# A change to a kernel

A Trainium2 kernel in Tile. Each change is traced through the code before it is run; then its result is given, and at the end why.

## The inputs

From the reference program:

~~~python
D_MODEL = 1024
BATCH = 1
SEQ = 256
DEPTH = 2
FOX_HEADS = 8
FOX_HEAD_DIM = 64
FOX_WIDTH = FOX_HEADS * FOX_HEAD_DIM
MLA_HEADS = 8
MLA_NOPE_DIM = 64
MLA_ROPE_DIM = 32
MLA_V_DIM = 64
MLA_WIDTH = MLA_HEADS * MLA_V_DIM
D_MIX = FOX_WIDTH + MLA_WIDTH
Q_LORA_RANK = 256
KV_LORA_RANK = 128
ROPE_THETA = 10000.0
IN_WIDTH = 3 * FOX_WIDTH + FOX_HEADS + Q_LORA_RANK + KV_LORA_RANK + MLA_ROPE_DIM
Q_BLOCK = 128
N_GROUPS = 8
EXPERTS_PER_GROUP = 4
N_EXPERTS = N_GROUPS * EXPERTS_PER_GROUP
TOP_K_IN_GROUP = 2
D_EXPERT = 256
EXPERT_BLOCK = 128
NORM_EPS = 1e-6
CONV_CH = D_MODEL // 2
CONV_WIDTH = 31
DIFF_QK_DIM = 64
DIFF_V_DIM = 2 * DIFF_QK_DIM
DIFF_HEADS = D_MODEL // 256
MOBA_HEAD_DIM = 64
MOBA_HEADS = D_MODEL // 128
MOBA_BLOCK = 256
MOBA_TOPK = 3
MOBA_Q_CHUNK = 32
ATTN_Q_BLOCK = 128
D_FF = 4 * D_MODEL
N_BRANCHES = 3
LN_EPS = 1e-5
NEG = -1e30
DEEPNORM_ALPHA = (2.0 * DEPTH) ** 0.25
DEEPNORM_BETA = (8.0 * DEPTH) ** -0.25
COLS_CONV = 2 * CONV_CH
def setup_inputs(seed=0):
    out = dict(first_inputs(seed))
    for name, value in second_inputs(seed + 1).items():
        if name != "x":
            out[name + "_2"] = value
    return out
def setup_inputs(seed=0):
    import zlib
    import numpy as np
    out = dict(_drawn_inputs(seed))
    spreads = {}
    factors = {'q_norm': 4.126,
     'final_norm': 2.898,
     'b_gate_2': 8.0,
     'conv_b_2': 8.0,
     'conv_ln_g_2': 44.344,
     'conv_ln_b_2': 46.475,
     'lam_q1_2': 8.0,
     'lam_k1_2': 8.0,
     'lam_q2_2': 64.0,
     'lam_k2_2': 64.0,
     'diff_subln_g_2': 50.204,
     'b_ff1_2': 7.959,
     'b_ff2_2': 2.894}
    for name, (base, spread) in spreads.items():
        noise = np.random.default_rng([zlib.crc32(name.encode()), seed]).standard_normal(out[name].shape)
        drawn = base * np.exp(spread * noise) if base else spread * noise
        out[name] = __import__('jax').numpy.asarray(drawn.astype(out[name].dtype))
    for name, factor in factors.items():
        out[name] = (out[name] * factor).astype(out[name].dtype)
    return out
~~~

## The kernel

This version passes the check below. Parts that the changes do not touch are left out, as marked.

~~~python
import math
from contextlib import ExitStack
import concourse.bass as bass
import concourse.tile as tile
from concourse import mybir
F32 = mybir.dt.float32
F32R = mybir.dt.float32r
BF16 = mybir.dt.bfloat16
I32 = mybir.dt.int32
AF = mybir.ActivationFunctionType
ALU = mybir.AluOpType
AX = mybir.AxisListType
PSUM = bass.MemoryType.PSUM
P = 128
S = 256
NT = 2
D = 1024
# ... lines 18 to 29 stand in the diff
C_ID, C_MASK, C_TRI, C_COS, C_SIN, C_IOTA, C_GM, C_INVF, C_ONE = 0, 128, 256, 384, 640, 896, 968, 976, 992
C_W = 1120
class Ctx:
    def __init__(self, tc, es, na):
# ... lines 34 to 36 left out
        self.es = es
        self.const = es.enter_context(tc.tile_pool(name="const", bufs=1))
        self.ring = es.enter_context(tc.tile_pool(name="ring", bufs=na))
# ... lines 40 to 42 left out
        self.stage = None
        self.flip = 0
        self.fifo = []
        self.filler = []
        self.fill_n = 0
    def pa(self, shape=(P, 512), dt=F32):
        return self._ps("a", shape, dt)
    def pb(self, shape=(P, 512), dt=F32):
        return self._ps("b", shape, dt)
# ... lines 52 to 54 left out
    def t(self, pool, shape, dt=F32, tag="", bufs=None):
        self.n += 1
        return pool.tile(list(shape), dt, tag=tag, name=f"{tag}_{self.n}", bufs=bufs)
    def prefetch(self, items):
        self.fifo += [self._load(src, n) for src, n in items]
    def load(self, src, n):
        return self.fifo.pop(0) if self.fifo else self._load(src, n)
# ... lines 62 to 76 left out
    def split_w(self, w, n, after=()):
        wh = self.t(self.stage, [P, 512], F32R, "wh")
        wl = self.t(self.stage, [P, 512], F32R, "wl")
        with ExitStack() as es:
# ... lines 81 to 88 stand in the diff
            self.filler.pop(0)()
    def mm3(self, out, lh, ll, rh, rl, start, stop):
        mm = self.nc.tensor.matmul
        mm(out, lh, rh, start=start, stop=False, skip_group_check=True)
        mm(out, lh, rl, start=False, stop=False, skip_group_check=True)
        mm(out, ll, rh, start=False, stop=stop, skip_group_check=True)
    def proj_T(self, chunks, xh, xl, nk, tag="a", after=()):
        out = [self._ps(tag, (P, 2, S), F32) for _ in range(2)]
        kc = nk // len(chunks)
        for k in range(nk):
            w = chunks[k // kc]
            o = (k % kc) * 512
            wh, wl = self.split_w(w[:, o:o + 512], 512, after if k >= N_EARLY else ())
            for f in range(4):
                self.mm3(out[f // 2][:, f % 2, :], wh[:, f * P:(f + 1) * P], wl[:, f * P:(f + 1) * P],
                         xh[:, k, :], xl[:, k, :], start=(k == 0 and f % 2 == 0), stop=(k == nk - 1))
        return out
    def proj_N(self, chunks, xh, xl, nk, n=512):
        out = [self.pa() for _ in range(NT)]
        kc = nk // len(chunks)
        for k in range(nk):
            w = chunks[k // kc]
            o = (k % kc) * n
            wh, wl = self.split_w(w[:, o:o + n], n)
            for t in range(NT):
                ts = slice(t * P, (t + 1) * P)
                self.mm3(out[t][:, 0:n], xh[:, k, ts], xl[:, k, ts], wh[:, 0:n], wl[:, 0:n],
                         start=(k == 0), stop=(k == nk - 1))
        return out
    def proj_rows(self, acc, chunk, k0, nkc, xh, xl, nk, late=True):
        def one(t, kk, dh, wh, wl):
            k, ts = k0 + kk, slice(t * P, (t + 1) * P)
            self.mm3(acc[t][dh], xh(k)[:, ts], xl(k)[:, ts], wh, wl, start=(k == 0), stop=(k == nk - 1))
        ws = []
        for kk in range(nkc):
            for dh in range(2):
                o = kk * D + dh * 512
                wh, wl = self.split_w(chunk[:, o:o + 512], 512)
                if late and k0 + nkc == nk:
                    ws.append((kk, dh, wh, wl))
                else:
                    for t in range(NT):
                        one(t, kk, dh, wh, wl)
        for t in range(NT):
            for w in sorted(ws, key=lambda w_: w_[1]):
                one(t, *w)
# ... lines 135 to 156 left out
    def copy(self, out, in_, scale=None):
        self.flip ^= 1
        if self.flip:
            if scale is None:
                self.nc.scalar.activation(out, in_, AF.Copy)
            else:
                self.nc.scalar.activation(out, in_, AF.Copy, scale=scale)
        else:
            if scale is None:
                self.nc.vector.tensor_copy(out, in_)
            else:
                self.nc.vector.tensor_scalar(out, in_, scale, None, op0=ALU.mult)
    def transposes(self, dst, srcs):
        for d, s in zip(dst, srcs):
            self.nc.tensor.transpose(d, s, self.ident[0:s.shape[0], 0:s.shape[0]])
    def scores(self, q, k, extra=None):
        mm = self.nc.tensor.matmul
        s = self.pb()
        for qt in range(2):
# ... lines 176 to 182 left out
            mm(d, self.identb, self.maskb, start=False, stop=True, skip_group_check=True)
        return s
    def softmax(self, pool, s, sums):
        e = self.t(pool, [P, 3 * P], F32, "e", bufs=4)
        nm = self.t(pool, [P, 2], F32, "nm")
# ... lines 188 to 193 stand in the diff
        pt = self.pb()
        self.transposes([pt[:, i * P:(i + 1) * P] for i in range(3)],
                        [e[:, i * P:(i + 1) * P] for i in range(3)])
        et = self.t(pool, [P, 3 * P], F32, "et")
        self.copy(et, pt[:, 0:3 * P])
        return et
    def pv(self, outs, et, v, first):
        mm = self.nc.tensor.matmul
# ... lines 202 to 204 left out
def bc(ap, shape):
    return ap.to_broadcast(list(shape))
# ... lines 207 to 211 left out
    c.ident = cs[:, C_ID:C_ID + P]
    c.tri = cs[:, C_TRI:C_TRI + P]
    c.ones = cs[:, C_ONE:C_ONE + P]
# ... lines 215 to 222 left out
def hilo_T(c, pool, xn, xh, xl, gain, bias=None):
    nc = c.nc
    for k2 in range(4):
        pt = c.pb((P, 2, S))
        for t in range(NT):
            c.transposes([pt[:, j, t * P:(t + 1) * P] for j in range(2)],
                         [xn[:, t, 2 * k2 + j::8] for j in range(2)])
        for j in range(2):
            k = 2 * k2 + j
            if bias is None:
                nc.scalar.activation(xh[:, k, :], pt[:, j, :], AF.Copy, scale=gain[:, k:k + 1])
                nc.vector.scalar_tensor_tensor(xl[:, k, :], pt[:, j, :], gain[:, k:k + 1],
                                               xh.bitcast(F32)[:, k, :], op0=ALU.mult, op1=ALU.subtract)
            else:
                f = c.t(pool, [P, S], F32, "hlf")
                nc.scalar.activation(f, pt[:, j, :], AF.Identity, scale=gain[:, k:k + 1], bias=bias[:, k:k + 1])
                nc.vector.tensor_copy(xh[:, k, :], f)
                nc.vector.tensor_tensor(xl[:, k, :], f, xh.bitcast(F32)[:, k, :], op=ALU.subtract)
def layer_norm_stats(c, pool, acc, res, y):
    nc = c.nc
    v = nc.vector
    nm = [c.t(pool, [P, 1], F32, "lnm") for _ in range(NT)]
    r = [c.t(pool, [P, 1], F32, "lnr") for _ in range(NT)]
    halves = [slice(dh * 512, (dh + 1) * 512) for dh in range(2)]
    sm = c.t(pool, [P, 2], F32, "lns")
    for dh, ds_ in enumerate(halves):
        v.scalar_tensor_tensor(y[:, 0, ds_], acc[0][dh], 1.0, res[:, 0, ds_], op0=ALU.mult, op1=ALU.add,
                               accum_out=sm[:, dh:dh + 1])
# ... lines 251 to 257 stand in the diff
        v.bn_stats(st[:, dh, :], y[:, 1, ds_])
    mv = c.t(pool, [P, 2], F32, "bnmv")
    v.bn_aggr(mv, st)
# ... lines 261 to 272 stand in the diff
    lam_init = 0.8 - 0.6 * math.exp(-0.3 * l)
    NV = 4 + 4 + 4 + 1 + 24 + 32
    rows1 = c.t(lp, [P, P], F32, "rows1")
    rows2 = c.t(lp, [P, P], F32, "rows2")
# ... lines 277 to 299 left out
        pt = c.pb()
# ... lines 301 to 316 left out
def second_layer(c, l, A, V, nxt, xin, xh, xl, last_out):
    nc, tc = c.nc, c.tc
    v, s, g, te = nc.vector, nc.scalar, nc.gpsimd, nc.tensor
    mm = te.matmul
    W = A["w_in_2"][l]
# ... lines 322 to 327 left out
    col, cw, bg, sg_g, nlam = (V[n] for n in ("col", "cw", "bg", "sg_g", "nlam"))
    mh, ml = xh, xl
    with ExitStack() as e2:
        ap_ = e2.enter_context(tc.tile_pool(name=f"ap{l}", bufs=1))
        wk = e2.enter_context(tc.tile_pool(name=f"wk{l}", bufs=2))
        c.stage = e2.enter_context(tc.tile_pool(name=f"st{l}", bufs=N_STAGE2))
        yT = {}
        def rope_proj(col0, scale, tag):
            out = c.t(ap_, [P, 4, S], F32, tag)
            raw = c.t(ap_, [P, 4, S], F32, "raw")
            rot = c.t(ap_, [P, 4, S], F32, "rot")
            pp = c.proj_T(wcols8(col0, W), xh, xl, NK)
            cos = c.cosq if scale else c.cos
            sin = c.sinq if scale else c.sin
            for b in range(2):
                s.activation(raw[:, 2 * b:2 * b + 2, :], pp[b], AF.Copy)
                v.tensor_tensor(out[:, 2 * b:2 * b + 2, :], pp[b], bc(cos.unsqueeze(1), (P, 2, S)), op=ALU.mult)
            for q in range(4):
                nc.scalar.dma_start(rot[32 * q:32 * q + 32], raw[32 * (q ^ 1):32 * (q ^ 1) + 32])
            v.tensor_tensor(rot, rot, bc(sin.unsqueeze(1), (P, 4, S)), op=ALU.mult)
            v.tensor_tensor(out, out, rot, op=ALU.add)
            return out
# ... lines 350 to 377 left out
        pg = c.proj_T(wcols8(512, W), xh, xl, NK)
# ... lines 379 to 384 left out
        def tap(f, w_):
            def emit():
                if w_ == 0:
                    s.activation(co[:, f, :], hc[:, f, 0:S], AF.Identity, scale=cw[:, 0, f:f + 1],
                                 bias=col("conv_b_2", f))
                else:
# ... lines 391 to 401 stand in the diff
        dv = v_proj(2048, "dv")
        don = c.t(ap_, [P, NT, 512], F32, "don")
        yT[1] = (c.t(ap_, [P, 4, S], F32R, "odh"), c.t(ap_, [P, 4, S], F32R, "odl"))
        for hp in range(2):
            op = c.pb((P, 2, NT, P))
# ... lines 407 to 439 left out
        for hg in range(2):
# ... lines 441 to 451 left out
            v.reciprocal(mr, sums)
            v.tensor_tensor(mon[:, :, 256 * hg:256 * hg + 256].rearrange("p t (h d) -> p t h d", h=4), mo,
# ... lines 454 to 459 stand in the diff
                s.activation(gt[:, 4 * i + f, :], pg[f // 2][:, f % 2, :], AF.Tanh, scale=0.5,
                             bias=bg[:, 4 * i + f:4 * i + f + 1])
        c.fill(len(c.filler))
# ... lines 463 to 516 left out
        acc = [[c.pa() for _ in range(2)] for _ in range(NT)]
        for cc in range(4):
            w = c.load(A["w_o_2"][l][cc * 256:(cc + 1) * 256, :].rearrange("(k p) f -> p k f", p=P), 2048)
            c.proj_rows(acc, w, 2 * cc, 2, lambda k: mh[:, k, :], lambda k: ml[:, k, :], 8)
    with ExitStack() as e2:
        ap_ = e2.enter_context(tc.tile_pool(name=f"fp{l}", bufs=1))
        wk = e2.enter_context(tc.tile_pool(name=f"fw{l}", bufs=2))
        c.stage = e2.enter_context(tc.tile_pool(name=f"fs{l}", bufs=N_STAGE2))
# ... lines 525 to 530 left out
        after = layer_norm_hat(c, wk, acc, xin, y)
        hilo_T(c, wk, y, xh, xl, *V["ln1"])
        def ff1(f4, after=()):
# ... lines 534 to 555 left out
        acc = [[c.pa() for _ in range(2)] for _ in range(NT)]
# ... lines 557 to 576 left out
        yn = c.t(ap_, [P, NT, D], F32, "yn")
        if last_out is None:
            after = layer_norm_hat(c, wk, acc, y, yn)
            hilo_T(c, wk, yn, xh, xl, *V["ln2"])
            def residual():
                for t in range(NT):
                    v.tensor_tensor(xin[:, t, :], yn[:, t, :], g2, op=ALU.mult)
# ... lines 584 to 590 stand in the diff
                    z = yn[:, t, ds_]
                    v.scalar_tensor_tensor(z, z, nm[t], g2[:, ds_], op0=ALU.add, op1=ALU.mult)
                    v.scalar_tensor_tensor(z, z, r[t], b2_[:, ds_], op0=ALU.mult, op1=ALU.add)
                    nc.sync.dma_start(last_out[t * P:(t + 1) * P, ds_], z)
# ... lines 595 to 601 left out
def second_block(c, A, h, ss, out):
    nc, tc = c.nc, c.tc
# ... lines 604 to 609 stand in the diff
            wk = e2.enter_context(tc.tile_pool(name="fnw", bufs=2))
            gcol = c.t(wk, [P, 8], F32, "fng", bufs=1)
            nc.scalar.dma_start(gcol, A["final_norm"].rearrange("(p k) -> p k", k=8))
            grow = c.t(wk, [P, D], F32, "fnr", bufs=1)
            nc.scalar.dma_start(grow, A["final_norm"].partition_broadcast(P))
            v.tensor_scalar(grow, grow, ALPHA, None, op0=ALU.mult)
            r = rstd_of(c, wk, ss)
            for t in range(NT):
                v.tensor_scalar(h[:, t, :], h[:, t, :], r[:, t:t + 1], None, op0=ALU.mult)
            hilo_T(c, wk, h, xh, xl, gcol)
# ... lines 620 to 627 stand in the diff
def const_array():
# ... lines 629 to 662 left out
    hi = 3.1415925
    cosF = c.t(c.const, [P, NT, 32], F32, "cosF")
    sinF = c.t(c.const, [P, NT, 32], F32, "sinF")
# ... lines 666 to 669 left out
    r2 = c.t(pool, [P, NT, 16], F32, "angr2")
# ... lines 671 to 673 left out
    v.tensor_tensor(r2, r2, m, op=ALU.add)
# ... lines 675 to 678 left out
def first_mixer(c, l, A, h, ss, xh, xl, vecs, qp, kp):
    nc, tc = c.nc, c.tc
    v, s, g = nc.vector, nc.scalar, nc.gpsimd
    mm = nc.tensor.matmul
    W = A["w_in"][l]
    Wr = W.rearrange("(p k) f -> p k f", k=8)
    def wc(col, n=512):
        return [c.load(Wr[:, 4 * kk:4 * kk + 4, col:col + n], 4 * n) for kk in range(2)]
# ... lines 687 to 709 stand in the diff
            for t in range(NT):
                junk = c.t(wk, [P, 256], BF16, "ljunk", bufs=1)
                s.activation(junk[:, 0:n], cp[:, t, c0:c0 + n], AF.Square, accum_out=sq[:, t:t + 1])
# ... lines 713 to 722 left out
            for k in range(nk):
                s.activation(oh[:, k, :], pt[:, k, :], AF.Copy, scale=gain[:, k:k + 1])
                v.scalar_tensor_tensor(ol[:, k, :], pt[:, k, :], gain[:, k:k + 1], oh.bitcast(F32)[:, k, :],
                                       op0=ALU.mult, op1=ALU.subtract)
# ... lines 727 to 732 stand in the diff
        kx = cp[:, :, 392:424]
        v.tensor_tensor(kr[:, :, 64:96], kx, c.cosF, op=ALU.mult)
        v.tensor_tensor(rt[:, :, 0:16], kx[:, :, 16:32], c.sinF[:, :, 0:16], op=ALU.mult)
# ... lines 736 to 742 stand in the diff
                wh, wl = c.split_w(w[:, k * 768 + c0:k * 768 + c0 + n], n)
                for t in range(NT):
                    ts = slice(t * P, (t + 1) * P)
                    c.mm3(pq[t][:, 0:n], cqh[:, k, ts], cql[:, k, ts], wh[:, 0:n], wl[:, 0:n],
# ... lines 747 to 766 left out
        pt = c.pb((P, S))
# ... lines 768 to 788 left out
        def heads(br):
            for hg in range(2):
# ... lines 791 to 825 left out
                for j in range(2):
                    f = 2 * hg + j
                    gn = vecs[:, (8 * l + 4 * br + f):(8 * l + 4 * br + f) + 1]
                    oh, ol = oT[br]
# ... lines 830 to 838 stand in the diff
        v.scalar_tensor_tensor(za, z, -1.0, z, op0=ALU.mult, op1=ALU.max)
        s.activation(za, za, AF.Exp, scale=-1.0)
        s.activation(za, za, AF.Ln, bias=1.0)
# ... lines 842 to 857 left out
        for src, tg in ((qp, "qpT"), (kp, "kpT")):
            pt = c.pb((P, 2, S))
            for hg in range(2):
                c.transposes([pt[:, hg, t * P:(t + 1) * P] for t in range(NT)],
                             [src[:, t, 4 * hg:4 * hg + 4, :].rearrange("p a b -> p (a b)") for t in range(NT)])
# ... lines 863 to 902 stand in the diff
    mm = nc.tensor.matmul
    with ExitStack() as es:
        ap_ = es.enter_context(tc.tile_pool(name=f"ep{l}", bufs=1))
        wk = es.enter_context(tc.tile_pool(name=f"ew{l}", bufs=2))
        gcol = c.t(ap_, [P, 8], F32, "gcol")
        nc.scalar.dma_start(gcol, A["ffn_norm"][l].rearrange("(p k) -> p k", k=8))
# ... lines 909 to 943 stand in the diff
            v.tensor_reduce(mx, x, axis=AX.X, op=ALU.max)
            eq = tl(n, tag + "e")
            v.tensor_tensor(eq, x, bc(mx.unsqueeze(2), (P, NT, n)), op=ALU.is_equal)
            ib = bc(iota.unsqueeze(1), (P, NT, n))
            v.tensor_tensor(eq, eq, ib, op=ALU.mult)
            mn = c.t(ap_, [P, NT], F32, tag + "m")
            v.tensor_reduce(mn, eq, axis=AX.X, op=ALU.min)
            v.tensor_tensor(oh, bc(mn.unsqueeze(2), (P, NT, n)), ib, op=ALU.is_equal)
        gm = c.cs[:, C_GM:C_GM + 8]
# ... lines 953 to 959 stand in the diff
        mm(pc[:, 1, :], c.onesb, oh[:, 0, :], start=False, stop=True, skip_group_check=True)
        mm(pc[:, 2, :], c.onesb, oh[:, 0, :], start=True, stop=False, skip_group_check=True)
        mm(pc[:, 2, :], c.onesb, oh[:, 1, :], start=False, stop=True, skip_group_check=True)
        rk = c.t(ap_, [P, NT], F32, "rk")
        tk = tl(8, "tk")
        v.tensor_tensor(tk, pc[:, 0:2, :], oh, op=ALU.mult)
# ... lines 966 to 978 stand in the diff
            for k2 in range(4):
                px = c.pb((P, 2, 4, CAP))
                for j in range(2):
                    k = 2 * k2 + j
# ... lines 983 to 986 left out
                for j in range(2):
                    k = 2 * k2 + j
                    if j:
                        s.activation(XG[:, gh, k], px[:, j], AF.Copy, scale=gcol[:, k:k + 1])
# ... lines 991 to 1001 stand in the diff
            s.activation(ex, ex, AF.Exp)
# ... lines 1003 to 1017 left out
            s.activation(m2, m2, AF.Exp)
            v.tensor_scalar(m1, m2, 1.0, None, op0=ALU.add)
            v.reciprocal(m1, m1)
            v.tensor_tensor(m1, m1, gw, op=ALU.mult)
# ... lines 1022 to 1041 stand in the diff
                    for j in range(2):
                        gp = 2 * gq + j
                        c.transposes([pt[:, j, t * P:(t + 1) * P] for t in range(NT)],
# ... lines 1045 to 1051 stand in the diff
                es2 = [4 * gi + 2 * pr + j for j in range(2)]
# ... lines 1053 to 1058 stand in the diff
            for i, w in enumerate(((wg0, wg1), (wu0, wu1))):
                for k in range(NK):
                    for j in range(2):
                        mm(ph[64 * j:64 * j + 64, i * 256:(i + 1) * 256], XG[:, gi // 4, k, gi % 4, :],
                           w[j][:, k * 256:(k + 1) * 256], start=(i == 0 and k == 0), stop=(k == NK - 1),
# ... lines 1064 to 1071 stand in the diff
                                   gs[:, gi, pr:pr + 1],
                                   ph[:, 256:512].rearrange("p (b a) -> p b a", a=2), op0=ALU.mult, op1=ALU.mult)
            pt = c.pb((P, 2, P))
# ... lines 1075 to 1077 left out
            for j, wd in enumerate((wd0, wd1)):
                for i in range(2):
                    for dh in range(2):
                        mm(py[64 * dh:64 * dh + 64, :], ht[:, i, 64 * j:64 * j + 64],
                           wd[:, i * D + dh * 512:i * D + dh * 512 + 512],
                           start=(pr == 0 and j == 0 and i == 0), stop=(pr == 1 and j == 1 and i == 1),
                           skip_group_check=True)
        def scatter(gi, py):
            yh = c.t(wk, [P, 512], F32R, "yh")
            yl = c.t(wk, [P, 512], F32R, "yl")
            s.activation(yh, py, AF.Copy)
            v.tensor_tensor(yl, py, yh.bitcast(F32), op=ALU.subtract)
            for t in range(NT):
# ... lines 1091 to 1097 stand in the diff
            for pr in range(2):
                expert_pair(gi, pr, py)
            if gi == 0:
                gather(1)
                one_hots_T()
            scatter(gi, py)
# ... lines 1104 to 1112 stand in the diff
    iota = c.cs[:, C_IOTA:C_IOTA + CAP]
    with ExitStack() as es:
        wk = es.enter_context(tc.tile_pool(name=f"ov{l}", bufs=1))
# ... lines 1116 to 1125 left out
        rk = rk0
# ... lines 1127 to 1140 left out
        v.tensor_tensor(tb, oh, bc(base.unsqueeze(1), (P, NT, 8)), op=ALU.mult)
# ... lines 1142 to 1147 left out
        slot = c.t(wk, [P, NT], F32, "slot")
# ... lines 1149 to 1160 left out
        with tc.For_i(0, rounds, 1) as r:
            gv = nc.values_load(ci[0:1, bass.ds(r + 1, 1)], engines=[mybir.EngineType.SP], min_val=0, max_val=7)
            mr = c.t(wk, [P, NT], F32, "mr")
            v.tensor_scalar(mr, rid, cr, None, op0=ALU.is_equal)
            oc = c.t(wk, [P, NT, CAP], F32, "oc")
            for t in range(NT):
                v.tensor_scalar(oc[:, t, :], iota, slot[:, t:t + 1], mr[:, t:t + 1], op0=ALU.is_equal, op1=ALU.mult)
# ... lines 1168 to 1182 stand in the diff
            v.tensor_copy(ot, po[0:64])
            py = [c.pb() for _ in range(2)]
            for e in range(4):
                ph = c.pb()
                for i, nm in enumerate(("w_gate", "w_up")):
                    src = A[nm][l, bass.ds(gv * 4 + e, 1)].rearrange("o (p k) f -> p (o k) f", k=8)
                    for kh in range(2):
                        w = c.t(wk, [P, 1024], F32, "ow", bufs=2)
                        nc.sync.dma_start(w.rearrange("p (k f) -> p k f", k=4), src[:, 4 * kh:4 * kh + 4, :])
                        for k in range(4 * kh, 4 * kh + 4):
                            o = (k - 4 * kh) * 256
# ... lines 1194 to 1200 stand in the diff
                pt = c.pb((P, 2, CAP))
                c.transposes([pt[:, i, :] for i in range(2)], [hs[:, i::2] for i in range(2)])
                ht = c.t(wk, [P, 2, CAP], F32, "oht")
# ... lines 1204 to 1220 left out
def first_block(c, A, h, ss):
    nc, tc = c.nc, c.tc
    v = nc.vector
# ... lines 1224 to 1232 stand in the diff
            nc.scalar.dma_start(rows[8 * l + 4:8 * l + 8, :], A["mla_out_norm"][l].rearrange("(c p) -> c p", p=P))
        nc.scalar.dma_start(rows[16:18, :], A["kv_norm"])
        pt = c.pb((P, P))
# ... lines 1236 to 1245 left out
        for l in range(DEPTH):
            with ExitStack() as e2:
                xp = e2.enter_context(tc.tile_pool(name=f"x1p{l}", bufs=1))
# ... lines 1249 to 1260 left out
def kernel_body(tc, A, out):
    with ExitStack() as es:
        c = Ctx(tc, es, 6)
        hp = es.enter_context(tc.tile_pool(name="hp", bufs=1))
        h = c.t(hp, [P, NT, D], F32, "h")
# ... lines 1266 to 1274 stand in the diff
    import numpy as _np
    import concourse.bacc as _bacc
    from concourse.bass_utils import run_bass_kernel_spmd as _run
    nc = _bacc.Bacc("TRN2", target_bir_lowering=False, num_devices=1)
    arrays, A = {}, {}
    for name in _INS + ["consts"]:
        a = const_array() if name == "consts" else _np.ascontiguousarray(inputs[name])
        arrays[f"in_{name}_dram"] = a
        A[name] = nc.dram_tensor(f"in_{name}_dram", a.shape, mybir.dt.from_np(a.dtype), kind="ExternalInput").ap()
# ... lines 1284 to 1288 left out
~~~

## The check

Each version is built for the chip and then run in the instruction-level simulator with its race detector on. The run must end, and the outputs must be finite and agree with the reference within bounds. A version can fail by a data race, a semaphore race, a deadlock, NaN or inf, wrong values, a read of memory that it has not written, or a refusal by the build. The simulator fills memory that was never written with NaN and refuses most reads of bytes that still belong to an earlier tile. Tile gives a tile its slot at its first write; tiles of one tag take their slots in the order in which the code first writes them, while other ready work may be reordered; a deadlock over slots is found when the kernel is built.

## Change 1, to the kernel above

~~~diff
--- before.py
+++ after.py
@@ -18,12 +18,13 @@
 NK = 8
 DEPTH = 2
 NEG = -1e30
-N_RING1 = 5
+N_RING1 = 4
 OVERFLOW_AFTER = 2
 CAP = 64
+N_STAGE1 = 4
 N_STAGE2 = 5
-CONV_FILL = 2
-N_EARLY = 5
+CONV_FILL = 1
+N_EARLY = 3
 ALPHA = (2.0 * DEPTH) ** 0.25
 RSQRT_MAGIC = float(0x5F3759DF)
 ROUND_MAGIC = 12582912.0
@@ -81,8 +82,10 @@
             for i in after:
                 es.enter_context(self.tc.issue_after(i.ins))
             self.nc.scalar.activation(wh[:, 0:n], w, AF.Copy)
-            self.nc.vector.tensor_tensor(wl[:, 0:n], w, wh.bitcast(F32)[:, 0:n], op=ALU.subtract)
-        self.fill(self.fill_n)
+            lo = self.nc.vector.tensor_tensor(wl[:, 0:n], w, wh.bitcast(F32)[:, 0:n], op=ALU.subtract)
+        if self.filler:
+            with self.tc.issue_after(lo.ins):
+                self.fill(self.fill_n)
         return wh, wl
     def fill(self, n):
         for _ in range(min(n, len(self.filler))):
@@ -188,6 +191,8 @@
         for qt in range(2):
             c = slice(0, P) if qt == 0 else slice(P, 3 * P)
             self.nc.vector.tensor_reduce(nm[:, qt:qt + 1], s[:, c], axis=AX.X, op=ALU.max, negate=True)
+        for qt in range(2):
+            c = slice(0, P) if qt == 0 else slice(P, 3 * P)
             self.nc.scalar.activation(e[:, c], s[:, c], AF.Exp, bias=nm[:, qt:qt + 1], accum_out=sums[qt])
         return e
     def eT(self, pool, e):
@@ -251,7 +256,7 @@
     v.tensor_scalar(nm[0], sm[:, 0:1], sm[:, 1:2], -1.0 / D, op0=ALU.add, op1=ALU.mult)
     q = c.t(pool, [P, 1], F32, "lnq")
     junk = c.t(pool, [P, D], BF16, "lnj", bufs=1)
-    sq = nc.scalar.activation(junk, y[:, 0, :], AF.Square, bias=nm[0], accum_out=q)
+    nc.scalar.activation(junk, y[:, 0, :], AF.Square, bias=nm[0], accum_out=q)
     st = c.t(pool, [P, 2, 6], F32, "bnst")
     for dh, ds_ in enumerate(halves):
         v.tensor_tensor(y[:, 1, ds_], acc[1][dh], res[:, 1, ds_], op=ALU.add)
@@ -261,12 +266,14 @@
     v.tensor_scalar(nm[1], mv[:, 0:1], -1.0, None, op0=ALU.mult)
     c.rsqrt(pool, r[0], q, 1, 1.0 / D, 1e-5)
     c.rsqrt(pool, r[1], mv[:, 1:2], 1, 1.0, 1e-5)
-    return nm, r, sq
+    return nm, r
 def layer_norm_hat(c, pool, acc, res, y):
-    nm, r, sq = layer_norm_stats(c, pool, acc, res, y)
-    for t in range(NT):
-        last = c.nc.vector.tensor_scalar(y[:, t, :], y[:, t, :], nm[t], r[t], op0=ALU.add, op1=ALU.mult)
-    return last, sq
+    nm, r = layer_norm_stats(c, pool, acc, res, y)
+    nr = c.t(pool, [P, 1], F32, "lnnr")
+    c.nc.vector.tensor_tensor(nr, nm[0], r[0], op=ALU.mult)
+    hat = c.nc.scalar.activation(y[:, 0, :], y[:, 0, :], AF.Identity, scale=r[0], bias=nr)
+    last = c.nc.vector.tensor_scalar(y[:, 1, :], y[:, 1, :], nm[1], r[1], op0=ALU.add, op1=ALU.mult)
+    return last, hat
 def layer_vectors(c, l, A, lp):
     nc = c.nc
     v, s = nc.vector, nc.scalar
@@ -391,11 +398,11 @@
                     v.scalar_tensor_tensor(co[:, f, :], hc[:, f, w_:w_ + S], cw[:, w_, f:f + 1], co[:, f, :],
                                            op0=ALU.mult, op1=ALU.add)
             return emit
+        c.filler = [tap(2 * fb + f, w_) for fb in range(2) for w_ in range(31) for f in range(2)]
+        dq = rope_proj(1024, True, "dq")
         if l == 0:
             V["vectors"]()
-        c.filler = [tap(2 * fb + f, w_) for fb in range(2) for w_ in range(31) for f in range(2)]
         c.fill_n = CONV_FILL
-        dq = rope_proj(1024, True, "dq")
         dk = rope_proj(1536, False, "dk")
         if l == 0:
             V["lam"]()
@@ -454,6 +461,7 @@
                             bc(mr.unsqueeze(3), (P, NT, 4, 64)), op=ALU.mult)
             to_T(mon, yT[2], 2 * hg, 2, None)
         gt = c.t(ap_, [P, 24, S], F32, "gt")
+        c.fill_n = 2
         for i in (2, 4, 3, 5, 0, 1):
             pg = c.proj_T(wcols8(4096 + i * 512, W), xh, xl, NK)
             for f in range(4):
@@ -584,7 +592,7 @@
                     v.tensor_tensor(xin[:, t, :], xin[:, t, :], b2_, op=ALU.add)
             residual()
         else:
-            nm, r, _ = layer_norm_stats(c, wk, acc, y, yn)
+            nm, r = layer_norm_stats(c, wk, acc, y, yn)
             for t in range(NT):
                 for dh in range(2):
                     ds_ = slice(dh * 512, (dh + 1) * 512)
@@ -604,6 +612,8 @@
     v = nc.vector
     with ExitStack() as es:
         xp = es.enter_context(tc.tile_pool(name="xp", bufs=1))
+        lp = es.enter_context(tc.tile_pool(name="lp", bufs=DEPTH))
+        V = [layer_vectors(c, l, A, lp) for l in range(DEPTH)]
         xh = c.t(xp, [P, NK, S], F32R, "x2h")
         xl = c.t(xp, [P, NK, S], F32R, "x2l")
         with ExitStack() as e2:
@@ -620,8 +630,6 @@
             for t in range(NT):
                 v.tensor_tensor(h[:, t, :], h[:, t, :], grow, op=ALU.mult)
         rope_consts(c)
-        lp = es.enter_context(tc.tile_pool(name="lp", bufs=DEPTH))
-        V = [layer_vectors(c, l, A, lp) for l in range(DEPTH)]
         for l in range(DEPTH):
             last = l == DEPTH - 1
             second_layer(c, l, A, V[l], None if last else V[l + 1], h, xh, xl, out if last else None)
@@ -687,23 +695,24 @@
     with ExitStack() as es:
         ap_ = es.enter_context(tc.tile_pool(name=f"mp{l}", bufs=1))
         wk = es.enter_context(tc.tile_pool(name=f"mw{l}", bufs=2))
-        c.stage = es.enter_context(tc.tile_pool(name=f"ms{l}", bufs=3))
+        c.stage = es.enter_context(tc.tile_pool(name=f"ms{l}", bufs=N_STAGE1))
         gcol = c.t(ap_, [P, 8], F32, "gcol")
         nc.scalar.dma_start(gcol, A["attn_norm"][l].rearrange("(p k) -> p k", k=8))
         qn = c.t(ap_, [P, 2], F32, "qn")
         nc.scalar.dma_start(qn, A["q_norm"][l].rearrange("(p k) -> p k", k=2))
         bf = c.t(ap_, [P, 8], F32, "bf")
         nc.scalar.dma_start(bf, A["b_f"][l].partition_broadcast(P))
-        xs = c.t(ap_, [P, NT, D], F32, "xs")
-        r = rstd_of(c, wk, ss)
-        for t in range(NT):
-            v.tensor_scalar(xs[:, t, :], h[:, t, :], r[:, t:t + 1], None, op0=ALU.mult)
-        hilo_T(c, wk, xs, xh, xl, gcol)
+        hilo_T(c, wk, h, xh, xl, gcol)
+        if l == 0:
+            for t in range(NT):
+                for dh in range(2):
+                    square_sums(c, h, ss, t, dh)
         NC_ = 424
         pp = c.proj_N(wc(1536, NC_), xh, xl, NK, NC_)
+        r = rstd_of(c, wk, ss, ap_)
         cp = c.t(ap_, [P, NT, NC_], F32, "cp")
         for t in range(NT):
-            s.activation(cp[:, t, :], pp[t][:, 0:NC_], AF.Copy)
+            s.activation(cp[:, t, :], pp[t][:, 0:NC_], AF.Copy, scale=r[:, t:t + 1])
         def latent(c0, n, gain, eps, tag):
             nk = n // P
             sq = c.t(wk, [P, NT], F32, "lss")
@@ -727,6 +736,24 @@
             return oh, ol
         cqh, cql = latent(8, 256, qn, 1e-6, "cq")
         ckh, ckl = latent(264, 128, vecs[:, 18 + l:19 + l], 1e-6, "ck")
+        dg = c.t(wk, [P, NT, P], F32, "dg", bufs=1)
+        for t in range(NT):
+            v.tensor_scalar(dg[:, t, :], c.ident, r[:, t:t + 1], None, op0=ALU.mult)
+        pr = c.pb((P, S))
+        for t in range(NT):
+            mm(pr[:, t * P:(t + 1) * P], c.ones, dg[:, t, :], start=(t == 0), stop=True, skip_group_check=True)
+        rrow = c.t(ap_, [P, S], F32, "rrow")
+        v.tensor_copy(rrow, pr)
+        def fox_T(col, tag, scale):
+            out = c.t(ap_, [P, 4, S], F32, tag)
+            pp = c.proj_T(wc(col), xh, xl, NK)
+            for b in range(2):
+                v.scalar_tensor_tensor(out[:, 2 * b:2 * b + 2, :], pp[b], scale, bc(rrow.unsqueeze(1), (P, 2, S)),
+                                       op0=ALU.mult, op1=ALU.mult)
+            return out
+        fq = fox_T(0, "fq", 0.125)
+        if l == 0:
+            c.cosF, c.sinF = position_tables(c, ap_, A["positions"])
         kr = c.t(ap_, [P, NT, 96], F32, "kr")
         g.memset(kr[:, :, 0:64], 0.0)
         rt = c.t(wk, [P, NT, 32], F32, "rt", bufs=1)
@@ -736,7 +763,7 @@
         v.tensor_tensor(rt[:, :, 16:32], kx[:, :, 0:16], c.sinF[:, :, 16:32], op=ALU.mult)
         v.tensor_tensor(kr[:, :, 64:96], kr[:, :, 64:96], rt, op=ALU.add)
         w = c.load(A["w_uq"][l].rearrange("(p k) f -> p k f", k=2), 1536)
-        ql = c.t(ap_, [P, NT, 768], F32, "xs")
+        ql = c.t(ap_, [P, NT, 768], F32, "om")
         for (c0, n) in ((0, 512), (512, 256)):
             pq = [c.pa() for _ in range(NT)]
             for k in range(2):
@@ -830,9 +857,14 @@
                     s.activation(oh[:, f, :], pt[:, j, :], AF.Copy, scale=gn)
                     v.scalar_tensor_tensor(ol[:, f, :], pt[:, j, :], gn, oh.bitcast(F32)[:, f, :],
                                            op0=ALU.mult, op1=ALU.subtract)
-        om = c.t(ap_, [P, 2, 4, S], F32R, "xs")
+        om = c.t(ap_, [P, 2, 4, S], F32R, "om")
         oT = ((xh, xl), (om[:, 0], om[:, 1]))
         heads(1)
+        fk = fox_T(512, "fk", 1.0)
+        fv = c.t(ap_, [P, NT, 512], F32, "fv")
+        pp = c.proj_N(wc(1024), xh, xl, NK)
+        for t in range(NT):
+            s.activation(fv[:, t, :], pp[t], AF.Copy, scale=r[:, t:t + 1])
         z = c.t(wk, [P, NT, 8], F32, "z", bufs=1)
         v.tensor_tensor(z, cp[:, :, 0:8], bc(bf.unsqueeze(1), (P, NT, 8)), op=ALU.add)
         za = c.t(wk, [P, NT, 8], F32, "za", bufs=1)
@@ -863,40 +895,30 @@
             tt = c.t(ap_, [P, 2, S], BF16, tg)
             v.tensor_copy(tt, pt)
             dT.append(tt)
-        fq = c.t(ap_, [P, 4, S], F32, "fq")
-        fk = c.t(ap_, [P, 4, S], F32, "fk")
-        fv = c.t(ap_, [P, NT, 512], F32, "fv")
-        pp = c.proj_T(wc(0), xh, xl, NK)
-        for b in range(2):
-            s.activation(fq[:, 2 * b:2 * b + 2, :], pp[b], AF.Copy, scale=0.125)
-        pp = c.proj_T(wc(512), xh, xl, NK)
-        for b in range(2):
-            c.copy(fk[:, 2 * b:2 * b + 2, :], pp[b])
-        pp = c.proj_N(wc(1024), xh, xl, NK)
-        for t in range(NT):
-            c.copy(fv[:, t, :], pp[t])
         heads(0)
-        acc = [[c.pa() for _ in range(2)] for _ in range(NT)]
-        for n_, cc in enumerate((2, 3, 0, 1)):
-            w = c.load(A["w_o"][l][cc * 256:(cc + 1) * 256, :].rearrange("(k p) f -> p k f", p=P), 2048)
-            hi, lo = oT[1 - n_ // 2]
-            c.proj_rows(acc, w, 2 * n_, 2, lambda k: hi[:, k % 4, :], lambda k: lo[:, k % 4, :], 8, False)
-        add_residual(c, acc, h, ss)
-def rstd_of(c, pool, ss):
+        for br in (1, 0):
+            hi, lo = oT[br]
+            Wo = A["w_o"][l][br * 512:(br + 1) * 512, :].rearrange("(k p) f -> p k f", p=P)
+            for dh in range(2):
+                ds_ = slice(dh * 512, (dh + 1) * 512)
+                w = c.load(Wo[:, :, ds_], 2048)
+                out = [c.pa() for _ in range(NT)]
+                ws = [c.split_w(w[:, k * 512:(k + 1) * 512], 512) for k in range(4)]
+                for t in range(NT):
+                    ts = slice(t * P, (t + 1) * P)
+                    for k, (wh, wl) in enumerate(ws):
+                        c.mm3(out[t], hi[:, k, ts], lo[:, k, ts], wh, wl, start=(k == 0), stop=(k == 3))
+                for t in range(NT):
+                    v.tensor_tensor(h[:, t, ds_], out[t], h[:, t, ds_], op=ALU.add)
+def rstd_of(c, pool, ss, keep=None):
     m = c.t(pool, [P, NT], F32, "rsm2")
     c.nc.vector.tensor_tensor(m, ss[:, :, 0], ss[:, :, 1], op=ALU.add)
-    r = c.t(pool, [P, NT], F32, "rstd")
+    r = c.t(keep or pool, [P, NT], F32, "rstd")
     c.rsqrt(pool, r, m, NT, 1.0 / D, 1e-6)
     return r
 def square_sums(c, h, ss, t, dh):
     junk = c.t(c.const, [P, 512], BF16, "junk", bufs=1)
     c.nc.scalar.activation(junk, h[:, t, dh * 512:(dh + 1) * 512], AF.Square, accum_out=ss[:, t, dh:dh + 1])
-def add_residual(c, acc, h, ss):
-    for t in range(NT):
-        for dh in range(2):
-            ds_ = slice(dh * 512, (dh + 1) * 512)
-            c.nc.vector.tensor_tensor(h[:, t, ds_], acc[t][dh], h[:, t, ds_], op=ALU.add)
-            square_sums(c, h, ss, t, dh)
 def first_moe(c, l, A, h, ss):
     nc, tc = c.nc, c.tc
     v, s, g = nc.vector, nc.scalar, nc.gpsimd
@@ -909,35 +931,26 @@
         wr = c.t(ap_, [P, 8, 40], F32, "wr")
         nc.scalar.dma_start(wr[:, :, 0:8], A["w_group"][l].rearrange("(p k) f -> p k f", k=8))
         nc.scalar.dma_start(wr[:, :, 8:40], A["w_router"][l].rearrange("(p k) f -> p k f", k=8))
-        xg = c.t(ap_, [P, NK, S], F32, "xgt")
-        for k2 in range(4):
-            pt = c.pb((P, 2, S))
-            for j in range(2):
-                k = 2 * k2 + j
-                c.transposes([pt[:, j, t * P:(t + 1) * P] for t in range(NT)],
-                             [h[:, t, k::8] for t in range(NT)])
-            for j in range(2):
-                k = 2 * k2 + j
-                s.activation(xg[:, k, :], pt[:, j, :], AF.Copy, scale=gcol[:, k:k + 1])
-        pl = c.pb((P, S))
-        for k in range(NK):
-            mm(pl[0:40, :], wr[:, k, :], xg[:, k, :], start=(k == 0), stop=(k == NK - 1))
-        r = rstd_of(c, wk, ss)
-        xs = c.t(ap_, [P, NT, D], F32, "xs")
+        v.tensor_tensor(wr, wr, bc(gcol.unsqueeze(2), (P, 8, 40)), op=ALU.mult)
+        xg = c.t(ap_, [P, NT, NK, P], F32, "xgt")
         xsh = c.t(ap_, [P, NT, NK, P], F32R, "xsh")
         xsl = c.t(ap_, [P, NT, NK, P], F32R, "xsl")
+        pl = c.pa((P, NT, 40))
         for t in range(NT):
-            v.tensor_scalar(xs[:, t, :], h[:, t, :], r[:, t:t + 1], None, op0=ALU.mult)
+            for kh in range(2):
+                pt = c.pb((P, 4, P))
+                c.transposes([pt[:, k, :] for k in range(4)], [h[:, t, 4 * kh + k::8] for k in range(4)])
+                if kh:
+                    v.tensor_copy(xg[:, t, 4:8, :], pt)
+                else:
+                    s.activation(xg[:, t, 0:4, :], pt, AF.Copy)
+            for k in range(NK):
+                mm(pl[:, t, :], xg[:, t, k, :], wr[:, k, :], start=(t == 0 and k == 0), stop=(k == NK - 1),
+                   skip_group_check=True)
         for t in range(NT):
-            xv = xs[:, t, :].rearrange("p (q k) -> p k q", k=8)
-            s.activation(xsh[:, t], xv, AF.Copy)
-            v.tensor_tensor(xsl[:, t], xv, xsh.bitcast(F32)[:, t], op=ALU.subtract)
-        lt = c.t(wk, [40, S], F32, "lt", bufs=1)
-        s.activation(lt, pl[0:40, :], AF.Copy)
-        pt = c.pb((P, NT, 40))
-        c.transposes([pt[:, t, :] for t in range(NT)], [lt[:, t * P:(t + 1) * P] for t in range(NT)])
-        lg = c.t(ap_, [P, NT, 40], F32, "lg")
-        v.tensor_tensor(lg, pt, bc(r.unsqueeze(2), (P, NT, 40)), op=ALU.mult)
+            hv = h[:, t, :].rearrange("p (q k) -> p k q", k=8)
+            s.activation(xsh[:, t], hv, AF.Copy)
+            v.tensor_tensor(xsl[:, t], hv, xsh.bitcast(F32)[:, t], op=ALU.subtract)
         def tl(n, tag, dt=F32):
             return c.t(ap_, [P, NT, n], dt, tag)
         def first_max(x, n, iota, oh, mx, tag):
@@ -953,7 +966,7 @@
         em = c.cs[:, C_GM + 4:C_GM + 8]
         oh = tl(8, "oh", BF16)
         gmax = c.t(ap_, [P, NT], F32, "gmax")
-        first_max(lg[:, :, 0:8], 8, gm, oh, gmax, "fg")
+        first_max(pl[:, :, 0:8], 8, gm, oh, gmax, "fg")
         pc = c.pb((P, 3, 8))
         mm(pc[:, 0, :], c.trib, oh[:, 0, :], start=True, stop=True, skip_group_check=True)
         mm(pc[:, 1, :], c.trib, oh[:, 1, :], start=True, stop=False, skip_group_check=True)
@@ -966,13 +979,11 @@
         v.tensor_reduce(rk, tk, axis=AX.X, op=ALU.add)
         iota = c.cs[:, C_IOTA + 1:C_IOTA + 1 + CAP]
         OH = c.t(ap_, [P, NT, 8, CAP], F32R, "OH")
-        eqs = c.t(ap_, [P, NT, CAP], F32, "eqs")
-        for t in range(NT):
-            v.tensor_scalar(eqs[:, t, :], iota, rk[:, t:t + 1], None, op0=ALU.is_equal)
         for gh in range(2):
             for t in range(NT):
-                v.tensor_tensor(OH[:, t, 4 * gh:4 * gh + 4], bc(eqs[:, t, :].unsqueeze(1), (P, 4, CAP)),
-                                bc(oh[:, t, 4 * gh:4 * gh + 4].unsqueeze(2), (P, 4, CAP)), op=ALU.mult)
+                v.scalar_tensor_tensor(OH[:, t, 4 * gh:4 * gh + 4], bc(iota.unsqueeze(1), (P, 4, CAP)), rk[:, t:t + 1],
+                                       bc(oh[:, t, 4 * gh:4 * gh + 4].unsqueeze(2), (P, 4, CAP)),
+                                       op0=ALU.is_equal, op1=ALU.mult)
         OHf = OH.bitcast(F32)
         XG = c.t(ap_, [P, 2, NK, 4, CAP], F32, "XG")
         def gather(gh):
@@ -991,11 +1002,18 @@
                     else:
                         v.tensor_scalar(XG[:, gh, k], px[:, j], gcol[:, k:k + 1], None, op0=ALU.mult)
         gather(0)
+        for t in range(NT):
+            for dh in range(2):
+                square_sums(c, h, ss, t, dh)
         OT = c.t(ap_, [P, 2, 4, S], F32R, "OT")
-        gs = c.t(ap_, [P, 8, 2], F32, "gs")
-        gate = tl(4, "gate")
+        gs = c.t(ap_, [P, 8, 3], F32, "gs")
+        gate = tl(5, "gate")
         cnt = c.t(ap_, [P, 8], F32, "cnt")
         def gates():
+            r = rstd_of(c, wk, ss, ap_)
+            lg = c.t(ap_, [P, NT, 40], F32, "lg")
+            v.tensor_tensor(lg, pl, bc(r.unsqueeze(2), (P, NT, 40)), op=ALU.mult)
+            v.tensor_tensor(gmax, gmax, r, op=ALU.mult)
             v.tensor_copy(cnt, pc[:, 2, :])
             ex = tl(8, "ex")
             v.tensor_tensor(ex, lg[:, :, 0:8], bc(gmax.unsqueeze(2), (P, NT, 8)), op=ALU.subtract)
@@ -1022,20 +1040,26 @@
             v.tensor_tensor(m2, m2, m1, op=ALU.mult)
             for t in range(NT):
                 v.tensor_scalar(s1[:, t, :], s1[:, t, :], m1[:, t:t + 1], None, op0=ALU.mult)
-                v.scalar_tensor_tensor(gate[:, t, :], s2[:, t, :], m2[:, t:t + 1], s1[:, t, :], op0=ALU.mult, op1=ALU.add)
-            pgt = c.pb((P, 8, 2))
+                v.scalar_tensor_tensor(gate[:, t, 0:4], s2[:, t, :], m2[:, t:t + 1], s1[:, t, :],
+                                       op0=ALU.mult, op1=ALU.add)
+            v.tensor_scalar(gate[:, :, 4], r, 0.5, None, op0=ALU.mult)
+            pgt = c.pb((P, 8, 3))
             for gi in range(8):
                 for j in range(2):
                     for t in range(NT):
-                        mm(pgt[64 * j:64 * j + 64, gi, :], OHf[:, t, gi, :], gate[:, t, j::2],
-                           start=(gi == 0 and t == 0), stop=(t == 1), skip_group_check=True)
-            v.tensor_scalar(gs, pgt, 0.5, None, op0=ALU.mult)
+                        mm(pgt[64 * j:64 * j + 64, gi, 0:2], OHf[:, t, gi, :], gate[:, t, j:4:2],
+                           start=(gi == 0 and t == 0), stop=False, skip_group_check=True)
+                        mm(pgt[64 * j:64 * j + 64, gi, 2:3], OHf[:, t, gi, :], gate[:, t, 4:5],
+                           start=False, stop=(t == 1), skip_group_check=True)
+            v.tensor_copy(gs, pgt)
+            sq = c.t(ap_, [P, 8], F32, "gsq")
+            v.scalar_tensor_tensor(sq, gs[:, :, 2], 2.0, gs[:, :, 2], op0=ALU.mult, op1=ALU.mult)
+            v.tensor_tensor(gs[:, :, 0:2], gs[:, :, 0:2], bc(sq.unsqueeze(2), (P, 8, 2)), op=ALU.mult)
         def one_hots_T():
             OHs = c.t(ap_, [P, NT, 4, 2, CAP], F32, "xgt")
             for t in range(NT):
-                for b in range(2):
-                    g.tensor_tensor(OHs[:, t, :, b, :], bc(eqs[:, t, :].unsqueeze(1), (P, 4, CAP)),
-                                    bc(oh[:, t, 1 - b::2].unsqueeze(2), (P, 4, CAP)), op=ALU.mult)
+                g.tensor_copy(OHs[:, t, :, 0, :], OHf[:, t, 1::2, :])
+                g.tensor_copy(OHs[:, t, :, 1, :], OHf[:, t, 0::2, :])
             for sw in range(2):
                 for gq in range(2):
                     pt = c.pb((P, 2, S))
@@ -1045,7 +1069,6 @@
                                      [(OHs[:, t, gp] if sw else OHf[:, t, 2 * gp:2 * gp + 2]).rearrange("p a b -> p (a b)")
                                       for t in range(NT)])
                     v.tensor_copy(OT[:, sw, 2 * gq:2 * gq + 2, :], pt)
-        acc = [[c.pa() for _ in range(2)] for _ in range(NT)]
         src = {}
         for gi in range(8):
             for pr in range(2):
@@ -1053,6 +1076,7 @@
                 src[gi, pr] = ([(A[nm][l, e].rearrange("(p k) f -> p k f", k=8), 2048)
                                 for nm in ("w_gate", "w_up") for e in es2]
                                + [(A["w_down"][l, e].rearrange("(p k) f -> p k f", k=2), 2048) for e in es2])
+        acc = [None]
         def expert_pair(gi, pr, py):
             wg0, wg1, wu0, wu1, wd0, wd1 = [c.load(*x_) for x_ in src[gi, pr]]
             ph = c.pb()
@@ -1064,8 +1088,9 @@
                            skip_group_check=True)
             if gi == 0 and pr == 0:
                 gates()
+                acc[0] = [[c.pa() for _ in range(2)] for _ in range(NT)]
             th = c.t(wk, [P, 256], F32, "th")
-            s.activation(th, ph[:, 0:256], AF.Tanh, scale=0.5)
+            s.activation(th, ph[:, 0:256], AF.Tanh, scale=gs[:, gi, 2:3])
             v.scalar_tensor_tensor(th, th, 1.0, ph[:, 0:256], op0=ALU.add, op1=ALU.mult)
             hs = c.t(wk, [P, 2, P], F32, "hs")
             v.scalar_tensor_tensor(hs.rearrange("p a b -> p b a"), th.rearrange("p (b a) -> p b a", a=2),
@@ -1091,7 +1116,7 @@
                 for dh in range(2):
                     for i, y_ in enumerate((yh, yl)):
                         d_ = slice(64 * dh, 64 * dh + 64)
-                        mm(acc[t][dh], OT[d_, (gi + dh) % 2, gi // 2, t * P:(t + 1) * P], y_[d_, :],
+                        mm(acc[0][t][dh], OT[d_, (gi + dh) % 2, gi // 2, t * P:(t + 1) * P], y_[d_, :],
                            start=(gi == 0 and i == 0), stop=(gi == 7 and i == 1))
         for gi in range(8):
             py = c.pb()
@@ -1104,9 +1129,13 @@
             if gi == OVERFLOW_AFTER:
                 nxt = [x_ for gj in range(gi + 1, 8) for pr in range(2) for x_ in src[gj, pr]]
                 c.prefetch(nxt[:sum(b for _, b in c.rings)])
-                moe_overflow(c, l, A, h, xs, oh, rk, cnt, gate, gcol)
-        add_residual(c, acc, h, ss)
-def moe_overflow(c, l, A, h, xs, oh, rk, cnt, gate, gcol):
+                moe_overflow(c, l, A, h, oh, rk, cnt, gate, gcol)
+        for t in range(NT):
+            for dh in range(2):
+                ds_ = slice(dh * 512, (dh + 1) * 512)
+                v.tensor_tensor(h[:, t, ds_], acc[0][t][dh], h[:, t, ds_], op=ALU.add)
+                square_sums(c, h, ss, t, dh)
+def moe_overflow(c, l, A, h, oh, rk, cnt, gate, gcol):
     nc, tc = c.nc, c.tc
     v, s = nc.vector, nc.scalar
     mm = nc.tensor.matmul
@@ -1168,15 +1197,18 @@
             px = c.pb((P, NK, CAP))
             for k in range(NK):
                 for t in range(NT):
-                    mm(px[:, k, :], xs[:, t, k::8], oc[:, t, :], start=(t == 0), stop=(t == 1))
+                    mm(px[:, k, :], h[:, t, k::8], oc[:, t, :], start=(t == 0), stop=(t == 1))
             X = c.t(wk, [P, NK, CAP], F32, "X")
             for k in range(NK):
                 s.activation(X[:, k, :], px[:, k, :], AF.Copy, scale=gcol[:, k:k + 1])
             pg = c.pb((P, 512))
             for t in range(NT):
-                mm(pg[0:64, 0:4], oc[:, t, :], gate[:, t, :], start=(t == 0), stop=(t == 1))
-            gs = c.t(wk, [64, 4], F32, "ogs")
-            v.tensor_scalar(gs, pg[0:64, 0:4], 0.5, None, op0=ALU.mult)
+                mm(pg[0:64, 0:5], oc[:, t, :], gate[:, t, :], start=(t == 0), stop=(t == 1))
+            gs = c.t(wk, [64, 5], F32, "ogs")
+            v.tensor_copy(gs, pg[0:64, 0:5])
+            r2 = c.t(wk, [64, 1], F32, "or2")
+            v.scalar_tensor_tensor(r2, gs[:, 4:5], 2.0, gs[:, 4:5], op0=ALU.mult, op1=ALU.mult)
+            v.tensor_scalar(gs[:, 0:4], gs[:, 0:4], r2, None, op0=ALU.mult)
             po = c.pb((P, S))
             c.transposes([po[0:64, t * P:(t + 1) * P] for t in range(NT)], [oc[:, t, :] for t in range(NT)])
             ot = c.t(wk, [64, S], F32, "oot")
@@ -1194,7 +1226,7 @@
                             mm(ph[0:64, i * 256:(i + 1) * 256], X[:, k, :], w[:, o:o + 256],
                                start=(k == 0), stop=(k == NK - 1), skip_group_check=True)
                 th = c.t(wk, [64, 256], F32, "oth")
-                s.activation(th, ph[0:64, 0:256], AF.Tanh, scale=0.5)
+                s.activation(th, ph[0:64, 0:256], AF.Tanh, scale=gs[:, 4:5])
                 v.scalar_tensor_tensor(th, th, 1.0, ph[0:64, 0:256], op0=ALU.add, op1=ALU.mult)
                 hs = c.t(wk, [64, 256], F32, "ohs")
                 v.scalar_tensor_tensor(hs, th, gs[:, e:e + 1], ph[0:64, 256:512], op0=ALU.mult, op1=ALU.mult)
@@ -1224,9 +1256,6 @@
     with ExitStack() as es:
         fp = es.enter_context(tc.tile_pool(name="fp", bufs=1))
         c.rings.append((es.enter_context(tc.tile_pool(name="ring1", bufs=N_RING1)), N_RING1))
-        with ExitStack() as e2:
-            wk = e2.enter_context(tc.tile_pool(name="pw", bufs=1))
-            c.cosF, c.sinF = position_tables(c, wk, A["positions"])
         rows = c.t(fp, [P, P], F32, "frows")
         for l in range(2):
             nc.scalar.dma_start(rows[8 * l:8 * l + 4, :], A["fox_out_norm"][l].rearrange("(c p) -> c p", p=P))
@@ -1266,9 +1295,6 @@
         tc.nc.sync.dma_start(h, A["x"].rearrange("o (t p) d -> p (o t) d", p=P))
         load_consts(c, A["consts"])
         ss = c.t(hp, [P, NT, 2], F32, "ss")
-        for t in range(NT):
-            for dh in range(2):
-                square_sums(c, h, ss, t, dh)
         first_block(c, A, h, ss)
         second_block(c, A, h, ss, out.rearrange("o s d -> (o s) d"))
 def kernel(**inputs):
~~~

### Trace

1. The hunks in order.
- Constants: ring1 5→4, new `N_STAGE1`=4, `CONV_FILL` 1, `N_EARLY` 3.
- `split_w`: the low split becomes `lo`; fillers run under `issue_after(lo.ins)`.
- `softmax`: both maxima, then both exponentials.
- Layer norm: half 0 is normalised on ScalarE with new `lnnr`; `hat` replaces `sq`.
- `second_layer`: `dq` moves before `V["vectors"]()`; `fill_n = 2` at the gates.
- `second_block`: `lp` and `V` move up.
- `first_mixer`: `xh`/`xl` come from raw `h`; `r` is applied later; `dg`, `rrow`, `fox_T` are added; tag `xs` becomes `om`; tables move in; `w_o` runs in four blocks.
- `rstd_of` gets `keep`.
- `first_moe`: raw `h`, `pl` in tag "a", `OH` in one op, `gate` width 5, `gs` width 3, `acc` late.
- `moe_overflow`: gathers `h`, `gs` width 5.
- `first_block` and `kernel_body`: tables and first square sums removed.

2. Fillers: can a tap run before its vectors exist? At l=0, `fill_n` is 0 from `Ctx`, and no printed line sets it before `dq`, so the eight splits of `dq` emit `fill(0)`. `V["vectors"]()` follows, and only then is `c.fill_n = CONV_FILL`. At l=1, `fill_n` is 2 from the gates, so `dq` emits 16 taps at once. The call is guarded by `l == 0`, so layer 1's vectors must already be traced in layer 0 (that line is left out). `hc` comes from the convolution projection ahead of `c.filler`. The 2·31·2 = 124 taps all end by `c.fill(len(c.filler))`.

3. Does `issue_after(lo.ins)` close a cycle? Each edge goes from a later-traced DVE tap to an earlier DVE split; taps with `w_ == 0` are ScalarE and get none. A tap needs `hc` and the earlier tap on the same `co` row, both already traced. Every edge points backward, so no cycle. With `after`, `N_EARLY`=3 lets three splits go early into five stage slots; the rest follow `last` and `hat`, which are traced before `hilo_T`.

4. Layer norm: y·r0 + nm0·r0 equals (y+nm0)·r0. `nr` is written before `hat` reads it, and AP scale with AP bias under `Identity` is the form `hilo_T` already has. Both callers unpack two values now. In `softmax`, both columns of `nm` are written before use and `sums` is untouched.

5. Moving `V`: `lp` is entered on `es` before `e2`, so `e2` still closes first. The body of `layer_vectors` is partly left out; its arguments are `c, l, A, lp`, and no printed line makes it depend on `rope_consts`.

6. `ss`: with the kernel-start writes gone, who writes it? In the l=0 mixer, `square_sums` writes all four columns before `rstd_of(c, wk, ss, ap_)`. The moe rewrites them after `gather(0)` and again after the final add. Layer 1's mixer and `final_norm` read that last set. Covered.

7. Mixer scaling: linear projections commute with a per-token factor. `cp` takes `scale=r[:, t:t+1]` with tokens on partitions, as does `fv`. `fq` and `fk` hold tokens along the free axis: `dg[:, t]` is diag(r), and ones.T @ diag(r) puts r[token] in every partition, so `rrow` is right. The second block in `pr` has start=False: its columns were cleared by the first matmul's start, and the Trainium skill's PSUM page says a clear bit means overwrite. `scalar_tensor_tensor` has one PSUM input and an SBUF broadcast; legal.

8. Are `xh`/`xl` overwritten before their last projection? `oT[0]` is `(xh, xl)`, written by `heads(0)`. `fq` is before `heads(1)`, and `fk` and `fv` follow it; `heads(1)` writes `om`. All projections are traced before `heads(0)`. `ql` ([P,2,768], 6 KiB) and `om` (8 KiB) share one slot as before under `xs`; `ql` is consumed before `heads(1)` as in the old order. Left-out lines 747–766 could rebind `r`; nothing printed does.

9. Tables: `position_tables` fills `cosF` in the const pool at l=0, and the first printed read is `kr` after it. Scratch goes to `ap_`, which has bufs=1 as the old `pw` had. Space: stage adds one `wh` and one `wl`, 4 KiB; ring1 drops one slot (8 KiB at 2048 fp32); `dg` and `rrow` are 1 KiB each. Growth is covered.

10. `w_o` blocks: `Wo[:, :, ds_]` is [P,4,512] = 2048. `ws` keeps four `wh` and four `wl` live; the stage has 4. For br=1 rows 512–1023 use `om`, k 0–3; for br=0 rows 0–511 use `xh`. Four splits, eight `mm3`, then release: the fifth split waits only on traced earlier matmuls. Two PSUM "a" tiles are live per trip. Each (t, dh) of `h` is added twice, once per branch; the right sum.

11. Router: `wr` times `gcol` has index (p,k), matching `h[:, t, 4*kh+k::8]`. `pl[:, 0]` opens with start at k=0; `pl[:, 1]` begins on clear bits, overwrites, then accumulates. `gmax` on unscaled logits picks the same group because r>0; it is scaled in `gates` before `ex`, matching `lg = pl*r`.

12. PSUM "a": could `pl` block `acc`? `acc` needs four. `pl` is last read by `lg` in `gates`, called before `acc[0]` is made, and `acc` is first written in `scatter`. `pl`'s last read needs `r`, whose chain uses no "a" tile. No slot cycle.

13. `OH`: (iota==rk)*oh equals the old product. `OHs` b=0 takes groups 1::2 and b=1 takes 0::2, as `1 - b::2` gave. GpSimd reads and writes SBUF only. `OHs` is 4 KiB inside the 8 KiB `xgt` slot, whose matmuls fed `pl`.

14. Gate algebra: column 4 is 0.5r, so `gs[..., 2]` is 0.5r per slot and tanh gets 0.5·r·x. `sq` = 2·(0.5r)² = 0.5r², so gate·0.5·r² multiplies raw (tanh+1)·g·u: exactly the old normalised value. `j:4:2` keeps two columns. In `pgt`, each half's start at gi=0, t=0 clears its own two quadrants; later first writes to columns overwrite, t=1 adds. Columns 0:2 never get stop=True; the PSUM page says `last_mm` has no effect, and `skip_group_check=True` is given. `gs` is written before the first `th` reads it.

15. Overflow gathers live `h`: is it already altered by an earlier round? `oc` is masked by `mr`, so a token appears in one round only; other tokens receive zeros. The update lines are left out, but `acc` reaches `h` only after the group loop. `gs` [64,5] and `r2` [64,1] match, and `r2` is 0.5r² by the same algebra. The first-half gathers use `xsh`/`xsl`, copied earlier.

16. Weighing: no printed line gives a fault. The riskiest new access is `pl` held in an accumulator bank until `gates`, closed by `acc` being first written only in `scatter`, after `gates()`; next is the overflow's read of `h`, closed by the one-round mask. What remains is left-out code and space. The forecast is a pass.

Verdict before the run: it passes the check (chance of passing: 86 in 100).

### Result

The version passed the check.

## Why change 1 passed

A near version deadlocked:

~~~text
DeadlockException: Deadlock detected!
Tile rsy_54_270 (needed by I-271, InstTensorScalarPtr from kernel.py::158) is waiting for a slot of tag 'rsy' of pool 'mp0' (bufs=1); all of that tag's slots are held by rsy_52_265.
Tile wh_149_628 (needed by I-630, InstActivation from kernel.py::84) is waiting for a slot of tag 'wh' of pool 'ms0' (bufs=4); all of that tag's slots are held by wh_126_537, wh_128_547, wh_132_561, wh_134_571.
Tile w_429_1775 (needed by I-1776, InstDMACopy from kernel.py::76) is waiting for a slot of tag 'w' of pool 'ring' (bufs=6); all of that tag's slots are held by w_143_618, w_352_1443, w_363_1489, w_374_1535, w_385_1581, w_428_1773.
[cut]
~~~

From that version to this one:

~~~diff
--- before.py
+++ after.py
@@ -710,5 +710,5 @@
         NC_ = 424
         pp = c.proj_N(wc(1536, NC_), xh, xl, NK, NC_)
-        r = rstd_of(c, ap_, ss)
+        r = rstd_of(c, wk, ss, ap_)
         cp = c.t(ap_, [P, NT, NC_], F32, "cp")
         for t in range(NT):
@@ -911,8 +911,8 @@
                 for t in range(NT):
                     v.tensor_tensor(h[:, t, ds_], out[t], h[:, t, ds_], op=ALU.add)
-def rstd_of(c, pool, ss):
+def rstd_of(c, pool, ss, keep=None):
     m = c.t(pool, [P, NT], F32, "rsm2")
     c.nc.vector.tensor_tensor(m, ss[:, :, 0], ss[:, :, 1], op=ALU.add)
-    r = c.t(pool, [P, NT], F32, "rstd")
+    r = c.t(keep or pool, [P, NT], F32, "rstd")
     c.rsqrt(pool, r, m, NT, 1.0 / D, 1e-6)
     return r
@@ -1011,5 +1011,5 @@
         cnt = c.t(ap_, [P, 8], F32, "cnt")
         def gates():
-            r = rstd_of(c, ap_, ss)
+            r = rstd_of(c, wk, ss, ap_)
             lg = c.t(ap_, [P, NT, 40], F32, "lg")
             v.tensor_tensor(lg, pl, bc(r.unsqueeze(2), (P, NT, 40)), op=ALU.mult)
~~~

The easiest break was the scratch of the reciprocal square root. `r = rstd_of(c, wk, ss, ap_)` keeps only the long-lived `rstd` tile in `ap_`; through `c.t(keep or pool, ...)` and `c.rsqrt(pool, r, m, ...)` the scratch stays in `wk`, opened with `bufs=2`.

The near version passed `ap_` as the pool, so scratch and result both went to `mp0`, opened with `bufs=1`. The message shows `rsy_54_270` waiting while `rsy_52_265` holds the only slot. The close name counters suggest both belong to one `rsqrt` call, with the later write likely reading the earlier tile; that body is left out. The earlier tile can then never be released. The rule comes from the message: a tile waits while all its tag's slots are held.

The rest is likely downstream: `cp` needs `r` to leave PSUM, so later matmuls stall and hold `wh` and ring slots. `gates` had the same argument with another `bufs=1` pool; the printed part of the message does not name it (not run on its own). The kernel before the change used `rstd_of(c, wk, ss)`, and its two slots protected the same scratch. The near version failed while building, so nothing reached a chip.

The trace in hindsight. No step decided this risk: step 1 lists "`rstd_of` gets `keep`", but no later step tests which pool receives the scratch. Step 12 says the `r` chain "uses no "a" tile" and leaves that chain's own slots uncounted. Recounts hold: 124 taps, 4 KiB for the extra stage pair, 8 KiB for the ring slot, four splits in four stage slots, 0.5r² in the gates. Steps 5, 9, 12 and 15 rested partly on left-out code: the `layer_vectors` body, the table scratch sizes, the count of "a" banks, and the round mask. The pass settles these for the build and, on the paths that ran, for the simulator; the chip was not run.

To carry over. When a change moves a helper's result into a longer-lived pool, check that the helper's scratch tags stay in a pool with as many slots as it holds at once; a `bufs=1` pool passed for everything can deadlock inside one call.
